# A change to a kernel

A Trainium2 kernel in raw Bass. Each change is traced through the code before it is run; then its result is given, and at the end why.

## The inputs

From the reference program:

~~~python
D_MODEL = 1024
BATCH = 1
SEQ = 4096
DEPTH = 1
HEAD_DIM = 64
SB_WIDTH = D_MODEL // 2
SB_HEADS = SB_WIDTH // HEAD_DIM
LRU_WIDTH = D_MODEL // 4
LRU_BLOCKS = LRU_WIDTH // HEAD_DIM
XA_WIDTH = D_MODEL // 4
XA_HEADS = XA_WIDTH // HEAD_DIM
D_MIX = SB_WIDTH + LRU_WIDTH + XA_WIDTH
N_MEM = 256
CONV_WIDTH = 4
LRU_C = 8.0
Q_BLOCK = 128
EPS = 1e-6
IN_SPLITS = (SB_WIDTH, SB_WIDTH, SB_WIDTH, SB_WIDTH, LRU_WIDTH, LRU_WIDTH, XA_WIDTH, XA_WIDTH)
D_IN = 4 * SB_WIDTH + 2 * LRU_WIDTH + 2 * XA_WIDTH
kernel_name = 'hymba_style_stickbreak_rglru_memxattn'
_drawn_inputs = setup_inputs
def setup_inputs(seed: int = 0) -> dict:
    key = jax.random.key(seed)
    ks = jax.random.split(key, 20)
    f32 = jnp.float32
    def gain(k, shape):
        return 1.0 + 0.02 * jax.random.normal(k, shape, f32)
    u = jax.random.uniform(ks[12], (DEPTH, LRU_WIDTH), f32, minval=0.9, maxval=0.999)
    a0 = u ** (1.0 / LRU_C)
    return {
        'x': jax.random.normal(ks[0], (BATCH, SEQ, D_MODEL), f32),
        'mem': jax.random.normal(ks[1], (BATCH, N_MEM, D_MODEL), f32),
        'norm_g': gain(ks[2], (DEPTH, D_MODEL)),
        'w_in': jax.random.normal(ks[3], (DEPTH, D_MODEL, D_IN), f32) * D_MODEL ** -0.5,
        'sb_q_g': gain(ks[4], (DEPTH, HEAD_DIM)),
        'sb_k_g': gain(ks[5], (DEPTH, HEAD_DIM)),
        'conv_w': jax.random.normal(ks[6], (DEPTH, CONV_WIDTH, LRU_WIDTH), f32) * CONV_WIDTH ** -0.5,
        'conv_b': 0.01 * jax.random.normal(ks[7], (DEPTH, LRU_WIDTH), f32),
        'w_rg': jax.random.normal(ks[8], (DEPTH, LRU_BLOCKS, HEAD_DIM, HEAD_DIM), f32) * HEAD_DIM ** -0.5,
        'b_rg': 0.01 * jax.random.normal(ks[9], (DEPTH, LRU_WIDTH), f32),
        'w_ig': jax.random.normal(ks[10], (DEPTH, LRU_BLOCKS, HEAD_DIM, HEAD_DIM), f32) * HEAD_DIM ** -0.5,
        'b_ig': 0.01 * jax.random.normal(ks[11], (DEPTH, LRU_WIDTH), f32),
        'lru_lambda': jnp.log(a0) - jnp.log1p(-a0),
        'xa_q_g': gain(ks[13], (DEPTH, HEAD_DIM)),
        'xa_k_g': gain(ks[14], (DEPTH, HEAD_DIM)),
        'mem_g': gain(ks[15], (DEPTH, D_MODEL)),
        'w_mem_kv': jax.random.normal(ks[16], (DEPTH, D_MODEL, 2 * XA_WIDTH), f32) * D_MODEL ** -0.5,
        'w_out': jax.random.normal(ks[17], (DEPTH, D_MIX, D_MODEL), f32) * D_MIX ** -0.5,
    }
def setup_inputs(seed=0):
    import zlib
    import numpy as np
    out = dict(_drawn_inputs(seed))
    spreads = {}
    factors = {'norm_g': 5.681,
     'sb_q_g': 8.0,
     'sb_k_g': 8.0,
     'conv_b': 12.635,
     'b_rg': 64.0,
     'b_ig': 64.0,
     'xa_q_g': 8.0,
     'xa_k_g': 8.0,
     'mem_g': 8.0}
    for name, (base, spread) in spreads.items():
        noise = np.random.default_rng([zlib.crc32(name.encode()), seed]).standard_normal(out[name].shape)
        drawn = base * np.exp(spread * noise) if base else spread * noise
        out[name] = __import__('jax').numpy.asarray(drawn.astype(out[name].dtype))
    for name, factor in factors.items():
        out[name] = (out[name] * factor).astype(out[name].dtype)
    return out
~~~

## The kernel

This version passes the check below. Parts that the changes do not touch are left out, as marked.

~~~python
from contextlib import ExitStack
import numpy as np
import concourse.bass as bass
from concourse import mybir
F32 = mybir.dt.float32
F16 = mybir.dt.float16
BF16 = mybir.dt.bfloat16
I32 = mybir.dt.int32
U32 = mybir.dt.uint32
ALU = mybir.AluOpType
ACT = mybir.ActivationFunctionType
AX = mybir.AxisListType
RMAX = bass.bass_isa.ReduceOp.max
P = 128
# ... lines 15 to 17 left out
WTOP = 2.0 ** 14
# ... lines 19 to 21 left out
QTOP = 2.0 ** 11
def hybrid_layer(nc, x, x_turned, mem, w_in_g, w_out_g, w_kv_v, per_partition, gain_rows, gate_blocks, out):
    S, D = x.shape[1], x.shape[2]
    NT = S // P
    KD = D // P
    GC = 512
    HD = 64
    HS = D // 2 // HD
    HX = D // 4 // HD
    NM = mem.shape[1]
    MT = NM // P
    LW = D // 4
    LH = LW // P
    TAPS = 4
    KT = 2
    ZSCALE = HD ** -0.5
    HALF = P // 2
    HW = P
    SEG = HW + 1
    HB = HS // 2
    G_Q, G_K, G_V, G_SG, G_LRU, G_XA = range(6)
    ORDER = [G_Q, G_K, G_XA, G_LRU, G_SG, G_V]
    OC = D // GC
    x_t = x[0].rearrange("(t p) d -> t p d", p=P)
    out_t = out[0].rearrange("(t p) d -> t p d", p=P)
# ... lines 47 to 54 left out
    with ctx:
# ... lines 56 to 65 left out
        wo_pair = sb("wo_pair", [P, OC, 2, KD, GC], F16)
        fail_g = sb("fail_and_take", [P, HS * SEG + HS * HW + HX * NM + 2 * GC])
        fail = fail_g[:, 0:HS * SEG].rearrange("p (h s) -> p h s", s=SEG)
        take = fail_g[:, HS * SEG:HS * SEG + HS * HW].rearrange("p (h s) -> p h s", s=HW)
        at = HS * SEG + HS * HW
# ... lines 71 to 73 left out
        xy = sb("xy", [P, D])
# ... lines 75 to 79 left out
        x_res = spare[:, KD * GC - D:KD * GC]
        y_hi = sb("y_hi", [P, KD, P], F16)
        y_lo = sb("y_lo", [P, KD, P], F16)
# ... lines 83 to 85 left out
        lx_raw = sb("lx_raw", [P, LW])
        v_sb = sb("v_sb", [P, 2, 2, GC], F16)
        k_t = sb("k_t", [P, 2, 2, HS // 2, HALF + P], F16)
        q_t = sb("q_t", [P, 2, HS // 2, P], F16)
        xq_t = sb("xq_t", [P, 2, HX // 2, P], F16)
        gate = sb("gate", [P, 2, D])
        turned = sb("turned", [P, 2, 2 * HB, P], F16)
        squares = turned[:, 0, :, :].rearrange("p c t -> p (c t)").bitcast(F32)
        mk_t = sb("mk_t", [P, 2, HX // 2, NM], F16)
        mv_pair = sb("mv_pair", [P, 2, MT, HX * HD], F16)
# ... lines 96 to 104 left out
        halves = spare[:, 0:D].bitcast(F16).rearrange("p (a c) -> p a c", a=2)
        y_halves = spare[:, D:2 * D].bitcast(F16).rearrange("p (a c) -> p a c", a=2)
        xq_halves = spare[:, 2 * D:2 * D + LW].bitcast(F16).rearrange("p (a c) -> p a c", a=2)
        rs_diag = spare[:, 2 * D + LW:2 * D + LW + P]
        h_sb = spare[:, KD * GC - D - LW:KD * GC - D].rearrange("p (h t) -> p h t", t=P)
        ident = sb("ident", [P, P])
# ... lines 111 to 116 left out
        at = 2 * KD + LH * TAPS
# ... lines 118 to 125 left out
        near_scale = few(2)
        past_scale = few(2)
# ... lines 128 to 150 left out
        carry = sb("carry", [P, 2, HS])
# ... lines 152 to 154 left out
        left = few(HS)
# ... lines 156 to 165 left out
        y_top = few(1)
        y_un = sb("y_un", [P, 2, OC])
# ... lines 168 to 185 left out
        bank = [ctx.enter_context(nc.psum_tensor(f"bank{i}", [P, GC], F32)) for i in range(8)]
        PROJ = bank[0:2]
        SCORE = bank[2:4]
        TURN = bank[4:6]
        SMALL = bank[6]
# ... lines 191 to 200 left out
        out_done = [sem(f"out_done{c}") for c in range(OC)]
        qk_turned = sem("qk_turned")
        w_turned = sem("w_turned")
        p_turned = sem("p_turned")
        y_turned = sem("y_turned")
# ... lines 206 to 208 left out
        stored = sem("stored")
        kept = {k: sem(k + "_kept") for k in ("q", "k", "v", "gate", "carry")}
        seen_made = sem("seen_made")
        masks_copied = sem("masks_copied")
# ... lines 213 to 221 left out
        zeroed = sem("zeroed")
# ... lines 223 to 246 left out
        mv_made = sem("mv_made")
        passed = sem("passed")
        alone = ("Pool", "SP")
        def have(eng, signal, tile, each=1, short=0, ahead_of_loop=False):
            if not isinstance(tile, int) or tile >= 0:
                eng.wait_ge(signal, each * (tile + 1) - short)
                if ahead_of_loop or (not isinstance(tile, int) and eng.engine.name in alone):
                    eng.sem_inc(passed, 1)
        def have_dma(eng, signal, tile):
            have(eng, signal, tile, 16)
# ... lines 257 to 264 left out
        def have_turned(eng, signal, tile):
            have(eng, signal, tile, 32)
        def stages(n):
# ... lines 268 to 273 stand in the diff
            with eng.Fori(1, NT // 2 - 1) as pair:
                body(2 * pair, 0)
# ... lines 276 to 309 left out
        def _(sp):
# ... lines 311 to 330 left out
            def keep(name, dst, src, tile, ready):
                for signal in ready:
                    have(sp, signal, tile)
# ... lines 334 to 348 stand in the diff
                if B:
                    have_dma(sp, kept["q"], n - 2)
# ... lines 351 to 356 left out
                if X and not (isinstance(n, int) and n < 0):
                    have(sp, s["y_low"], n - 2)
                    have(sp, s["x_sq"], n)
                    sp.dma_start(xy[:, :], x_t[n + 1]).then_inc(x_loaded, 16)
                    have(sp, s["x_lo_done"], n)
                    sp.dma_start(x_t32[:, :, :], x_turned[n + 1]).then_inc(xt_loaded, 16)
                if isinstance(n, int) and n == 0:
                    for c in range(4, CH):
                        load_chunk(c)
# ... lines 366 to 380 stand in the diff
                    have_dma(sp, kept["q"], n - 1)
# ... lines 382 to 397 left out
                if A:
# ... lines 399 to 402 left out
                    have(sp, s["heads"], n - 1)
                    have_dma(sp, v_back_old, n - 1)
# ... lines 405 to 414 stand in the diff
                                 (carry[:, 0, :], carry_kept[i]), (x_res, out_t[i])):
                    sp.dma_start(dst, src).then_inc(far_loaded, 16)
                with sp.Fori(0, n_steps) as j:
                    key = nc.s_assert_within(i - 1 - j, 0, NT - 2)
                    sp.dma_start(k_t[:, 0, :, :, HALF:], k_kept[key]).then_inc(far_kv, 16)
# ... lines 420 to 422 left out
                sp.dma_start(out_t[i], x_res).then_inc(far_stored, 16)
# ... lines 424 to 426 left out
        def _(pool):
# ... lines 428 to 432 left out
            def band_masks():
                pool.wait_ge(zeroed, 2)
                by_head = restart[:, :].rearrange("p (h s) -> p h s", s=SEG)
                pool.memset(by_head[:, :, HW:SEG], 1.0)
                pool.affine_select(out=by_head[:, :, HALF:HW], in_=by_head[:, :, HALF:HW], compare_op=ALU.is_gt, fill=1.0,
                                   base=0, pattern=[[0, HB], [-1, HALF]], channel_multiplier=1)
                pool.affine_select(out=seen[:, :], in_=seen[:, :], compare_op=ALU.is_gt, fill=0.0, base=0,
                                   pattern=[[-1, HALF]], channel_multiplier=1).then_inc(seen_made, 1)
            def memory_rows():
                pool.wait_ge(m_sq, MT)
                pool.tensor_scalar(rs_m[:, 0:MT], ss_m[:, 0:MT], 1.0 / D, EPS, ALU.mult, ALU.add).then_inc(m_mid, 1)
                pool.wait_ge(m_mid, 1)
                pool.tensor_tensor(rs_m[:, 0:MT], rs_m[:, 0:MT], mhalf_c[:, :].to_broadcast([P, MT]), ALU.pow
                                   ).then_inc(m_rs, 1)
            def memory_heads():
                pool.wait_ge(m_kv_sum, MT)
                pool.tensor_scalar(rs_m[:, :], ss_m[:, :], 1.0 / HD, EPS, ALU.mult, ALU.add).then_inc(m_mid, 1)
                pool.wait_ge(m_mid, 2)
                pool.tensor_tensor(rs_m[:, :], rs_m[:, :], mhalf_c[:, :].to_broadcast([P, MT * HX]), ALU.pow
                                   ).then_inc(m_rs, 1)
# ... lines 453 to 468 stand in the diff
                        pool.wait_ge(w_step, GAIN_STEPS)
                    pool.tensor_tensor(k_raw[:, :, :], k_raw[:, :, :], k_gain[:, :].unsqueeze(1).to_broadcast([P, HS, HD]),
# ... lines 471 to 473 left out
                    pool.tensor_scalar(rs[:, :], ss[:, :], 1.0 / HD, EPS, ALU.mult, ALU.add).then_inc(s["rs_mid"], 1)
# ... lines 475 to 477 left out
                if isinstance(n, int) and n == 1:
                    pool.wait_ge(w_lo, CH)
                    pool.memset(h_sb, 0.0).then_inc(zeroed, 1)
                    pool.wait_ge(zeroed, 4)
                if B:
                    have(pool, s["gates_read"], n - 1)
                    have(pool, s["conv"], n - 1, TAPS)
                    pool.tensor_tensor(in_g[:, :, :], in_g[:, :, :], xc[:, :, :], ALU.mult).then_inc(s["ui_done"], 1)
# ... lines 486 to 491 stand in the diff
                    pool.tensor_scalar(rs_x[:, :], ss_x[:, :], 1.0 / D / XTOP ** 2, EPS / XTOP ** 2, ALU.mult, ALU.add
# ... lines 493 to 495 left out
                if first:
                    memory_heads()
                    pool.wait_ge(w_sum, CH)
                    pool.memset(k_t[:, 0, :, :, 0:HALF], 0.0).then_inc(zeroed, 1)
# ... lines 500 to 506 left out
        def _(act):
            def memory_rows():
                act.wait_ge(mem_loaded, 16)
                for m in range(MT):
                    act.activation(mem_t[:, 0:D // NM, :].rearrange("p k m -> p (k m)"), mem_raw[:, m, :], ACT.Square,
                                   accum_out=ss_m[:, m:m + 1]).then_inc(m_sq, 1)
                    act.wait_ge(m_sq, m + 1)
# ... lines 514 to 534 left out
            def chunk_high(c, part=None):
# ... lines 536 to 543 left out
                for i, ks in enumerate(pieces(c)):
                    if part not in (None, i):
                        continue
                    dst = w_pair[:, ORDER[c], 0, ks, :] if c < 6 else wo_pair[:, c - 6, 0, ks, :]
                    factor = g_scaled[:, c % 2, i:i + 1] if c < 6 else g_scaled[:, c % 2, 0:1]
                    act.activation(dst, stage[STAGE[c]][:, ks, :], ACT.Copy, scale=factor).then_inc(w_hi, 1)
# ... lines 550 to 554 left out
            def body(n, p):
# ... lines 556 to 567 stand in the diff
                    last.then_inc(s["k_halo"], 1)
                if A:
# ... lines 570 to 572 left out
                    act.activation(q_raw[:, :, :], PROJ[0][:, :].rearrange("p (h d) -> p h d", d=HD), ACT.Copy,
                                   scale=unscale[:, G_Q:G_Q + 1])
                    act.activation(squares, PROJ[0][:, :], ACT.Square, scale=unscale[:, G_Q:G_Q + 1]
                                   ).then_inc(s["q_read"], 1)
# ... lines 577 to 591 stand in the diff
                    act.activation(k_raw[:, :, :], PROJ[1][:, :].rearrange("p (h d) -> p h d", d=HD), ACT.Copy,
                                   scale=unscale[:, G_K:G_K + 1])
# ... lines 594 to 602 left out
                if A:
# ... lines 604 to 607 left out
                    act.activation(xq_raw[:, :, :], PROJ[0][:, 0:HX * HD].rearrange("p (h d) -> p h d", d=HD), ACT.Copy,
                                   scale=u)
                    act.activation(squares[:, 0:HX * HD], PROJ[0][:, 0:HX * HD], ACT.Square, scale=u)
                    act.activation(gate[:, p, D - HX * HD:D], PROJ[0][:, HX * HD:GC], ACT.Sigmoid, scale=u
                                   ).then_inc(s["xa_read"], 1)
# ... lines 613 to 623 stand in the diff
                    if isinstance(n, int) and n == 1:
                        act.wait_ge(mv_made, 2)
                    for g, (dst, bias) in enumerate(((rec_g, brg), (in_g, big))):
                        for h in range(LH):
                            at = (g * LH + h) * P
                            last = act.activation(dst[:, h, :], SMALL[:, at:at + P], ACT.Sigmoid, bias=bias[:, h:h + 1])
                    last.then_inc(s["gates_read"], 1)
# ... lines 631 to 681 left out
                if B:
                    have(act, s["p_done"], n - 1)
# ... lines 684 to 689 stand in the diff
                    if not isinstance(n, int) or n:
                        have_dma(act, v_back_old, n - 2)
# ... lines 692 to 697 stand in the diff
                        have(act, proj_done[5], n)
                    act.activation(x_hi[:, :, :], x_t32[:, :, :], ACT.Copy).then_inc(s["x_hi_done"], 1)
# ... lines 700 to 735 left out
        def _(dve):
# ... lines 737 to 889 left out
            def body(n, p):
                X, A, B, C = stages(n)
                q = 1 - p
                first = isinstance(n, int) and n == 0
# ... lines 894 to 898 left out
                if first:
# ... lines 900 to 902 left out
                    chunk_factor(1)
# ... lines 904 to 921 stand in the diff
                                last = dve.tensor_scalar(xc[:, h, :], tap, cw[:, h, 0:1], cb[:, h:h + 1], ALU.mult, ALU.add)
                            else:
# ... lines 924 to 929 stand in the diff
                    have(dve, signal, n)
# ... lines 931 to 949 stand in the diff
                    if isinstance(n, int) and n < 0:
                        dve.wait_ge(ident_moved, 32)
                    dve.tensor_scalar(diagonal_of(n + 1), ident[:, :], rs_x[:, :], None, ALU.mult).then_inc(s["x_diag"], 1)
                def scale_rows():
                    have(dve, s["x_wide"], n + 1)
                    have_dma(dve, xt_loaded, n + 1)
                    dve.tensor_tensor(x_t32[:, :, :], x_t32[:, :, :],
                                      SMALL[:, 0:P].unsqueeze(1).to_broadcast([P, KD, P]), ALU.mult
                                      ).then_inc(s["x_scaled"], 1)
                def silu(signal, done, src, cols, group):
                    have(dve, signal, n)
                    dve.scalar_tensor_tensor(gate[:, p, cols], src, unscale[:, group:group + 1], gate[:, p, cols],
                                             ALU.mult, ALU.mult).then_inc(done, 1)
# ... lines 963 to 968 left out
                if A:
                    head_sums(s["k_read"], s["k_sum"], HS, HS)
# ... lines 971 to 991 stand in the diff
                    lru_rate()
                if B:
                    have(dve, s["xa_scores"], n - 1)
                    for odd in range(2):
                        last = dve.tensor_reduce(mx[:, odd::2], SCORE[odd][:, :].rearrange("p (h s) -> p h s", s=NM),
                                                 AX.X, ALU.max)
# ... lines 998 to 1003 stand in the diff
                    for raw, at, heads in ((q_raw, 0, HS), (k_raw, HS, HS), (xq_raw, 2 * HS, HX)):
# ... lines 1005 to 1018 left out
                if A:
                    silu(s["lru_read"], s["gate_l"], PROJ[1][:, LW:GC], slice(D // 2, D // 2 + LW), G_LRU)
                    have(dve, s["qk_high"], n)
                    for raw, high, low in zip((q_raw, k_raw, xq_raw), halves_of_heads(n, 0), halves_of_heads(n, 1)):
                        scale = QTOP if raw is not k_raw else gain_inv[:, 0:1]
# ... lines 1024 to 1049 left out
                if B:
# ... lines 1051 to 1055 left out
                                             ALU.mult, ALU.mult).then_inc(s["gx_done"], 1)
# ... lines 1057 to 1062 stand in the diff
                                             ALU.mult, ALU.subtract).then_inc(s["v_read"], 1)
# ... lines 1064 to 1072 left out
                if C:
                    have(dve, out_done[0], n - 2)
# ... lines 1075 to 1083 stand in the diff
                    if X:
# ... lines 1085 to 1088 left out
                    dve.tensor_tensor(xy[:, GC + LW:D], SMALL[:, 0:HX * HD], gate[:, q, GC + LW:D], ALU.mult
                                      ).then_inc(s["y_mixed"], 1)
# ... lines 1091 to 1094 left out
                if B:
# ... lines 1096 to 1105 left out
                    dve.reciprocal(y_inv[:, :], y_exp[:, :]).then_inc(s["y_steps"], 1)
# ... lines 1107 to 1117 stand in the diff
            gain_scales()
            steps(dve, body)
            dve.wait_ge(s["left_done"], NT)
            dve.tensor_reduce(left_max[:, :], left[:, :], AX.X, ALU.max).then_inc(left_top, 1)
# ... lines 1122 to 1184 left out
        def _(pe):
# ... lines 1186 to 1202 left out
            def memory_product(m, part):
                pe.wait_ge(kv_loaded, 16)
                pe.wait_ge(m_evac, MT)
# ... lines 1206 to 1210 left out
            def memory_keys_turn():
                pe.wait_ge(m_kv_norm, 1)
# ... lines 1213 to 1224 stand in the diff
                static = isinstance(n, int)
                def project(c, free):
# ... lines 1227 to 1229 left out
                        pe.wait_ge(w_lo, c + 1)
# ... lines 1231 to 1236 stand in the diff
                    chunk_wide(1)
# ... lines 1238 to 1240 left out
                project(0, [(s["gate_sb"], n - 1), (s["out0_read"], n - 3)])
# ... lines 1242 to 1269 stand in the diff
                    chunk_wide(3)
# ... lines 1271 to 1274 left out
                if B:
                    have(pe, s["sig"], n - 1)
                    for c in range(HX // 2):
                        for a, b in ((0, 0), (0, 1), (1, 0)):
                            for odd in range(2):
                                r = slice(odd * HD, (odd + 1) * HD)
                                last = pe.matmul(SCORE[odd][:, c * NM:(c + 1) * NM], xq_t[r, a, c, :], mk_t[r, b, c, :],
# ... lines 1282 to 1287 stand in the diff
                        for h in range(LH):
                            at = (g * LH + h) * P
# ... lines 1290 to 1295 left out
                def spread_rows():
# ... lines 1297 to 1299 left out
                    pe.matmul(SMALL[:, 0:P], ones[:, :], diagonal_of(n + 1), start=True, stop=True).then_inc(s["x_wide"], 1)
                if static and n == 0:
                    spread_rows()
                project(4, [(s["gate_x"], n)])
# ... lines 1304 to 1311 stand in the diff
                    for h in range(HS):
                        cols = slice(h * HD, (h + 1) * HD)
                        for hi_lo, part in ((0, 0), (0, 1), (1, 0)):
                            for top, v in ((0, v_back), (HALF, v_sb)):
# ... lines 1316 to 1321 stand in the diff
                if static and n == 0:
# ... lines 1323 to 1354 stand in the diff
                with pe.Fori(0, n_steps) as j:
# ... lines 1356 to 1369 left out
                    for h in range(HS):
                        cols = slice(h * HD, (h + 1) * HD)
# ... lines 1372 to 1432 left out
~~~

## The check

Each version is built for the chip and then run in the instruction-level simulator with its race detector on. The run must end, and the outputs must be finite and agree with the reference within bounds. A version can fail by a data race, a semaphore race, a deadlock, NaN or inf, wrong values, a read of memory that it has not written, or a refusal by the build. The simulator fills memory that was never written with NaN and refuses most reads of bytes that still belong to an earlier tile.

## Change 1, to the kernel above

~~~diff
--- before.py
+++ after.py
@@ -268,6 +268,8 @@
             if not isinstance(n, int):
                 return True, True, True, True
             return tuple(0 <= n + d < NT for d in (1, 0, -1, -2))
+        def near_end(n):
+            return tuple(isinstance(n, int) and n == at for at in (NT - 1, NT, NT + 1))
         def steps(eng, body):
             for n in (-1, 0, 1):
                 body(n, n % 2)
@@ -334,15 +336,31 @@
                 sp.dma_start(dst[tile], src).then_inc(kept[name], 16)
             def turn(dst, src, signal):
                 sp.dma_start(dst, src, transpose=True).then_inc(signal, 16)
+            def store(tile):
+                have(sp, s["out_ready"], tile)
+                sp.dma_start(out_t[tile], x_res).then_inc(stored, 16)
+                have_dma(sp, stored, tile)
             def body(n, p):
                 X, A, B, C = stages(n)
+                last, after, end = near_end(n)
                 q = 1 - p
+                def weights_turned(d):
+                    have(sp, s["w_high"], n - d)
+                    have(sp, s["heads"], n - d - 1)
+                    have(sp, s["mixed"], n - d - 1)
+                    if A:
+                        have(sp, s["xq_sum"], n)
+                    turn(turned[:, 0], halves[:, 0, :], w_turned)
+                    have(sp, s["w_low"], n - d)
+                    turn(turned[:, 1], halves[:, 1, :], w_turned)
                 if C:
                     have(sp, s["y_high"], n - 2)
                     have(sp, out_done[1], n - 3)
                     turn(y_hi[:, :, :], y_halves[:, 0, :], y_turned)
                     have(sp, s["y_low"], n - 2)
                     turn(y_lo[:, :, :], y_halves[:, 1, :], y_turned)
+                    if after or end:
+                        store(n - 3)
                     if isinstance(n, int) and n == 2:
                         sp.wait_ge(w_lo, CH)
                     sp.dma_start(x_res, x_t[n - 2]).then_inc(res_loaded, 16)
@@ -366,15 +384,8 @@
                     sp.wait_ge(seen_made, 1)
                     sp.dma_start(seen[HALF:P, :], seen[0:HALF, :]).then_inc(masks_copied, 16)
                     sp.dma_start(restart[HALF:P, :], restart[0:HALF, :]).then_inc(masks_copied, 16)
-                if B:
-                    have(sp, s["w_high"], n - 1)
-                    have(sp, s["heads"], n - 2)
-                    have(sp, s["mixed"], n - 2)
-                    if A:
-                        have(sp, s["xq_sum"], n)
-                    turn(turned[:, 0], halves[:, 0, :], w_turned)
-                    have(sp, s["w_low"], n - 1)
-                    turn(turned[:, 1], halves[:, 1, :], w_turned)
+                if B and not after:
+                    weights_turned(1)
                 if A:
                     if isinstance(n, int) and n == 0:
                         sp.wait_ge(w_sum, CH)
@@ -405,10 +416,10 @@
                     have_dma(sp, v_back_new, n - 1)
                     sp.dma_start(v_back[HALF:P, p, :, :], v_sb[0:HALF, p, :, :]).then_inc(v_back_old, 16)
                     sp.dma_start(v_back[0:HALF, q, :, :], v_sb[HALF:P, p, :, :]).then_inc(v_back_new, 16)
-                if C:
-                    have(sp, s["out_ready"], n - 2)
-                    sp.dma_start(out_t[n - 2], x_res).then_inc(stored, 16)
-                    have_dma(sp, stored, n - 2)
+                if last:
+                    weights_turned(0)
+                if C and not (last or after):
+                    store(n - 2)
             steps(sp, body)
             def row(i, w, before, n_steps):
                 for dst, src in ((q_t[:, :, :, :], q_kept[i]), (gate[:, 0, 0:GC], gate_kept[i]),
@@ -453,16 +464,19 @@
             def body(n, p):
                 X, A, B, C = stages(n)
                 first = isinstance(n, int) and n == 0
-                if first:
-                    memory_rows()
-                    band_masks()
-                if B:
-                    if isinstance(n, int) and n == 1:
-                        pool.wait_ge(masks_copied, 32)
-                    have(pool, s["sig"], n - 1)
+                last, after, end = near_end(n)
+                def mask(d):
+                    have(pool, s["sig"], n - d)
                     pool.tensor_tensor(take[:, :, HALF:], take[:, :, HALF:],
                                        seen[:, :].unsqueeze(1).to_broadcast([P, HS, HALF]), ALU.mult
                                        ).then_inc(s["masked"], 1)
+                if first:
+                    memory_rows()
+                    band_masks()
+                if B and not after:
+                    if isinstance(n, int) and n == 1:
+                        pool.wait_ge(masks_copied, 32)
+                    mask(1)
                 if A:
                     have(pool, s["k_read"], n)
                     if isinstance(n, int) and n == 0:
@@ -486,6 +500,8 @@
                     have(pool, s["beta_done"], n - 1)
                     have(pool, s["ui_done"], n - 1)
                     pool.tensor_tensor(in_g[:, :, :], in_g[:, :, :], beta[:, :, :], ALU.mult).then_inc(s["u_done"], 1)
+                if last:
+                    mask(0)
                 if X:
                     have(pool, s["x_sq"], n + 1)
                     have(pool, s["x_diag"], n)
@@ -556,12 +572,25 @@
                 X, A, B, C = stages(n)
                 q = 1 - p
                 first = isinstance(n, int) and n == 0
+                last_one, after, end = near_end(n)
+                def sigmoids(d):
+                    have(act, s["scores"], n - d)
+                    for odd in range(2):
+                        z = SCORE[odd][:, :].rearrange("p (h s) -> p h s", s=HW)
+                        act.activation(fail[:, odd::2, 0:HW], z, ACT.Sigmoid, scale=past_scale[:, 0:1])
+                        last = act.activation(take[:, odd::2, :], z, ACT.Sigmoid, scale=near_scale[:, 0:1])
+                    last.then_inc(s["sig"], 1)
+                def weights_high(d):
+                    have(act, s["w"], n - d)
+                    have_turned(act, p_turned, n - d - 1)
+                    act.activation(halves[:, 0, :], take[:, :, :].rearrange("p h s -> p (h s)"), ACT.Copy, scale=WTOP
+                                   ).then_inc(s["w_high"], 1)
                 if first:
                     chunk_sum(1)
                     chunk_high(0)
                     chunk_high(1)
                     chunk_sum(2)
-                if B:
+                if B and not after:
                     have(act, qk_turned, n - 1, 96)
                     for part in range(2):
                         last = act.activation(k_t[:, p, part, :, 0:HALF], k_t[:, q, part, :, P:], ACT.Copy)
@@ -577,15 +606,10 @@
                 if first:
                     chunk_sum(3)
                     chunk_high(2)
-                if B:
+                if B and not after:
                     if isinstance(n, int) and n == 1:
                         act.wait_ge(fail_ones, 1)
-                    have(act, s["scores"], n - 1)
-                    for odd in range(2):
-                        z = SCORE[odd][:, :].rearrange("p (h s) -> p h s", s=HW)
-                        act.activation(fail[:, odd::2, 0:HW], z, ACT.Sigmoid, scale=past_scale[:, 0:1])
-                        last = act.activation(take[:, odd::2, :], z, ACT.Sigmoid, scale=near_scale[:, 0:1])
-                    last.then_inc(s["sig"], 1)
+                    sigmoids(1)
                 if A:
                     have(act, proj_done[1], n)
                     have(act, s["q_sum"], n)
@@ -613,11 +637,8 @@
                 if first:
                     chunk_sum(5)
                     chunk_high(4)
-                if B:
-                    have(act, s["w"], n - 1)
-                    have_turned(act, p_turned, n - 2)
-                    act.activation(halves[:, 0, :], take[:, :, :].rearrange("p h s -> p (h s)"), ACT.Copy, scale=WTOP
-                                   ).then_inc(s["w_high"], 1)
+                if B and not after:
+                    weights_high(1)
                 if B:
                     have(act, s["gates_done"], n - 1)
                     have(act, s["h_done"], n - 2)
@@ -684,6 +705,9 @@
                     have_turned(act, w_turned, n - 1)
                     act.activation(halves[:, 0, :], probs[:, :, :].rearrange("p h m -> p (h m)"), ACT.Copy, scale=WTOP
                                    ).then_inc(s["p_high"], 1)
+                if last_one:
+                    have(act, s["w_low"], n - 1)
+                    sigmoids(0)
                 if A:
                     have(act, proj_done[5], n)
                     have(act, s["heads"], n - 1)
@@ -692,6 +716,8 @@
                         have_dma(act, v_back_new, n - 2)
                     have_dma(act, kept["v"], n - 1)
                     act.activation(v_sb[:, p, 0, :], PROJ[1][:, :], ACT.Copy, scale=VDOWN).then_inc(s["v_hi"], 1)
+                if last_one:
+                    weights_high(0)
                 if X:
                     have(act, s["x_scaled"], n + 1)
                     if A:
@@ -904,18 +930,19 @@
                     chunk_low(1)
                     chunk_top(2)
                     chunk_rows(2)
-                if B:
-                    have(dve, s["turned_lx"], n - 1)
+                last_one, after, end = near_end(n)
+                def convolution(d):
+                    have(dve, s["turned_lx"], n - d)
                     dve.tensor_copy(conv_in[:, :, 0:TAPS - 1], conv_in[:, :, P:P + TAPS - 1]).then_inc(s["halo"], 1)
-                    have(dve, s["halo"], n - 1)
+                    have(dve, s["halo"], n - d)
                     dve.tensor_copy(conv_in[:, :, TAPS - 1:], SMALL[:, 2 * P:4 * P].rearrange("p (h t) -> p h t", t=P)
                                     ).then_inc(s["lx_evac"], 1)
-                    have(dve, s["lx_evac"], n - 1)
+                    have(dve, s["lx_evac"], n - d)
                     if isinstance(n, int) and n == 1:
                         dve.wait_ge(qk_turned, 96)
                     for j in range(TAPS):
                         if j:
-                            have(dve, s["conv"], n - 1, TAPS, TAPS - j)
+                            have(dve, s["conv"], n - d, TAPS, TAPS - j)
                         for h in range(LH):
                             tap = conv_in[:, h, j:j + P]
                             if j == 0:
@@ -924,6 +951,8 @@
                                 last = dve.scalar_tensor_tensor(xc[:, h, :], tap, cw[:, h, j:j + 1], xc[:, h, :],
                                                                 ALU.mult, ALU.add)
                         last.then_inc(s["conv"], 1)
+                if B and not after:
+                    convolution(1)
                     if isinstance(n, int) and n == 1:
                         memory_values_split()
                 def head_sums(signal, done, at, heads):
@@ -931,19 +960,39 @@
                     dve.tensor_reduce(ss[:, at:at + heads],
                                       squares[:, 0:heads * HD].rearrange("p (h d) -> p h d", d=HD), AX.X, ALU.add
                                       ).then_inc(done, 1)
-                def stick():
+                def stick(d):
                     if isinstance(n, int) and n == 1:
                         dve.wait_ge(masks_copied, 32)
-                    have(dve, s["masked"], n - 1)
+                    have(dve, s["masked"], n - d)
                     for half in range(2):
                         flat = fail_g[:, half * HB * SEG:(half + 1) * HB * SEG][:, ::-1]
                         last = dve.tensor_tensor_scan(flat, flat, restart[:, ::-1], 1.0, ALU.mult, ALU.max)
                     last.then_inc(s["scan"], 1)
-                    have(dve, s["scan"], n - 1)
-                    have_dma(dve, kept["carry"], n - 2)
-                    dve.tensor_copy(carry[:, q, :], fail[:, :, 0])
+                    have(dve, s["scan"], n - d)
+                    have_dma(dve, kept["carry"], n - d - 1)
+                    now = carry[:, (p, q)[d], :]
+                    dve.tensor_copy(now, fail[:, :, 0])
                     dve.tensor_tensor(take[:, :, :], take[:, :, :], fail[:, :, 1:SEG], ALU.mult
                                       ).then_inc(s["w"], 1)
+                    if isinstance(n, int) and n == 1:
+                        dve.memset(left[:, :], 0.0).then_inc(s["left_done"], 1)
+                    else:
+                        have(dve, s["w"], n - d)
+                        have(dve, s["left_done"], n - d - 1)
+                        dve.tensor_tensor(left[:, :], left[:, :], now, ALU.max).then_inc(s["left_done"], 1)
+                def weights_low(d):
+                    have(dve, s["w_high"], n - d)
+                    dve.scalar_tensor_tensor(halves[:, 1, :], take[:, :, :].rearrange("p h s -> p (h s)"), WTOP,
+                                             halves[:, 0, :], ALU.mult, ALU.subtract).then_inc(s["w_low"], 1)
+                def second_half(tile, parity):
+                    have(dve, out_done[1], tile)
+                    dve.scalar_tensor_tensor(x_res[:, GC:D], PROJ[1][:, :], y_un[:, parity, 1:2], x_res[:, GC:D],
+                                             ALU.mult, ALU.add).then_inc(s["out_ready"], 1)
+                def mix_low(d):
+                    have(dve, s["y_high"], n - d)
+                    have(dve, s["y_factor"], n - d)
+                    dve.scalar_tensor_tensor(y_halves[:, 1, :], xy[:, :], y_top[:, :], y_halves[:, 0, :],
+                                             ALU.mult, ALU.subtract).then_inc(s["y_low"], 1)
                 def row_diagonal():
                     have(dve, s["x_rs"], n + 1)
                     have(dve, s["x_wide"], n)
@@ -971,21 +1020,13 @@
                 if first:
                     next_chunk(3)
                     lru_start()
-                if B:
-                    stick()
-                    if isinstance(n, int) and n == 1:
-                        dve.memset(left[:, :], 0.0).then_inc(s["left_done"], 1)
-                    else:
-                        have(dve, s["w"], n - 1)
-                        have(dve, s["left_done"], n - 2)
-                        dve.tensor_tensor(left[:, :], left[:, :], carry[:, q, :], ALU.max).then_inc(s["left_done"], 1)
+                if B and not after:
+                    stick(1)
                 if A:
                     head_sums(s["xa_read"], s["xq_sum"], 2 * HS, HX)
                     silu(s["xa_read"], s["gate_x"], PROJ[0][:, HX * HD:GC], slice(D - HX * HD, D), G_XA)
-                if B:
-                    have(dve, s["w_high"], n - 1)
-                    dve.scalar_tensor_tensor(halves[:, 1, :], take[:, :, :].rearrange("p h s -> p (h s)"), WTOP,
-                                             halves[:, 0, :], ALU.mult, ALU.subtract).then_inc(s["w_low"], 1)
+                if B and not after:
+                    weights_low(1)
                 if first:
                     next_chunk(4)
                 if isinstance(n, int) and n == 1:
@@ -998,6 +1039,9 @@
                     last.then_inc(s["mx_done"], 1)
                     have(dve, s["mx_done"], n - 1)
                     dve.tensor_scalar(neg_mx[:, :], mx[:, :], past_scale[:, 1:2], None, ALU.mult).then_inc(s["neg_done"], 1)
+                if after:
+                    mix_low(2)
+                    second_half(n - 3, q)
                 if A:
                     have(dve, s["rs_done"], n)
                     have(dve, s["k_gained"], n)
@@ -1057,6 +1101,9 @@
                     have(dve, s["p_high"], n - 1)
                     dve.scalar_tensor_tensor(halves[:, 1, :], probs[:, :, :].rearrange("p h m -> p (h m)"), WTOP,
                                              halves[:, 0, :], ALU.mult, ALU.subtract).then_inc(s["p_low"], 1)
+                if last_one:
+                    convolution(0)
+                    stick(0)
                 if A:
                     have(dve, s["v_hi"], n)
                     dve.scalar_tensor_tensor(v_sb[:, p, 1, :], PROJ[1][:, :], VDOWN, v_sb[:, p, 0, :],
@@ -1075,9 +1122,10 @@
                     have_dma(dve, res_loaded, n - 2)
                     dve.scalar_tensor_tensor(x_res[:, 0:GC], PROJ[0][:, :], y_un[:, p, 0:1], x_res[:, 0:GC],
                                              ALU.mult, ALU.add).then_inc(s["out0_read"], 1)
-                    have(dve, out_done[1], n - 2)
-                    dve.scalar_tensor_tensor(x_res[:, GC:D], PROJ[1][:, :], y_un[:, p, 1:2], x_res[:, GC:D],
-                                             ALU.mult, ALU.add).then_inc(s["out_ready"], 1)
+                    if not (last_one or after):
+                        second_half(n - 2, p)
+                if last_one:
+                    weights_low(0)
                 if B:
                     have(dve, s["mixed"], n - 1)
                     have(dve, s["gx_done"], n - 1)
@@ -1107,11 +1155,10 @@
                     have(dve, s["y_steps"], n - 1, 4)
                     have(dve, s["y_high"], n - 2)
                     dve.tensor_scalar(y_top[:, :], y_inv[:, :], TOP, None, ALU.mult).then_inc(s["y_factor"], 1)
-                if B:
-                    have(dve, s["y_high"], n - 1)
-                    have(dve, s["y_factor"], n - 1)
-                    dve.scalar_tensor_tensor(y_halves[:, 1, :], xy[:, :], y_top[:, :], y_halves[:, 0, :],
-                                             ALU.mult, ALU.subtract).then_inc(s["y_low"], 1)
+                if B and not last_one:
+                    mix_low(1)
+                if after:
+                    second_half(n - 2, p)
             dve.memset(ident_rows, 0.0).then_inc(ident_rows_made, 1)
             dve.wait_ge(ident_rows_made, 1)
             dve.memset(gate[:, 1, 0:1], 1.0).then_inc(ident_rows_made, 1)
@@ -1213,12 +1260,13 @@
                 for c in range(MT * HX // 2):
                     last = pe.transpose(TURN[0][:, c * P:(c + 1) * P], mk_raw[:, c * P:(c + 1) * P], ident[:, :])
                 last.then_inc(m_turned, 1)
-            def pair_product(dst, hi, lo, pair, done):
-                for k in range(KD):
+            def pair_product(dst, hi, lo, pair, done, ks=range(KD)):
+                for k in ks:
                     pe.matmul(dst, hi[:, k, :], pair[:, 0, k, :], start=k == 0, stop=False)
                     pe.matmul(dst, hi[:, k, :], pair[:, 1, k, :], start=False, stop=False)
                     last = pe.matmul(dst, lo[:, k, :], pair[:, 0, k, :], start=False, stop=k == KD - 1)
-                last.then_inc(done, 1)
+                if k == KD - 1:
+                    last.then_inc(done, 1)
             def body(n, p):
                 X, A, B, C = stages(n)
                 q = 1 - p
@@ -1231,6 +1279,63 @@
                     for signal, tile in free:
                         have(pe, signal, tile)
                     pair_product(PROJ[c % 2][:, :], x_hi, x_lo, w_pair[:, ORDER[c]], proj_done[c])
+                last_one, after, end = near_end(n)
+                def near_scores(d):
+                    have(pe, s["lru_read"], n - d)
+                    have(pe, s["y_mixed"], n - 2)
+                    if d == 0:
+                        have(pe, s["gates_read"], n - 1)
+                    for c in range(LH):
+                        last = pe.transpose(SMALL[:, (2 + c) * P:(3 + c) * P], lx_raw[:, c * P:(c + 1) * P], ident[:, :])
+                    last.then_inc(s["turned_lx"], 1)
+                    if static and n == 1:
+                        pe.wait_ge(zeroed, 3)
+                    have(pe, qk_turned, n - d, 96)
+                    have(pe, s["k_halo"], n - d - 1)
+                    have(pe, s["p_done"], n - d - 1, ahead_of_loop=True)
+                    keys = k_t[:, (p, q)[d]]
+                    for c in range(HS // 2):
+                        for a, b in ((0, 0), (0, 1), (1, 0)):
+                            for top in (0, HALF):
+                                for odd in range(2):
+                                    r = slice(odd * HD, (odd + 1) * HD)
+                                    last = pe.matmul(SCORE[odd][top:top + HALF, c * HW:(c + 1) * HW],
+                                                     q_t[r, a, c, top:top + HALF], keys[r, b, c, top:top + HW],
+                                                     start=a + b == 0, stop=a == 1)
+                    last.then_inc(s["scores"], 1)
+                def out_first():
+                    have_turned(pe, y_turned, n - 2)
+                    if A:
+                        have(pe, s["gate_sb"], n)
+                    else:
+                        have(pe, s["out0_read"], n - 3)
+                    pair_product(PROJ[0][:, :], y_hi, y_lo, wo_pair[:, 0], out_done[0])
+                def out_second(ks=range(KD)):
+                    if A:
+                        have(pe, s["v_read"], n)
+                    elif 0 in ks:
+                        have(pe, s["out_ready"], n - 3)
+                    pair_product(PROJ[1][:, :], y_hi, y_lo, wo_pair[:, 1], out_done[1], ks)
+                def values_product():
+                    have_turned(pe, p_turned, n - 1)
+                    have(pe, s["gates_read"], n - 1)
+                    if static and n == 1:
+                        pe.wait_ge(mv_made, 2)
+                    if X:
+                        have(pe, s["x_scaled"], n + 1)
+                    if last_one:
+                        have(pe, s["lx_evac"], n)
+                    for h in range(HX):
+                        cols = slice(h * HD, (h + 1) * HD)
+                        for m in range(MT):
+                            hi, lo = turned[:, 0, MT * h + m, :], turned[:, 1, MT * h + m, :]
+                            pe.matmul(SMALL[:, cols], hi, mv_pair[:, 0, m, cols], start=m == 0, stop=False)
+                            pe.matmul(SMALL[:, cols], hi, mv_pair[:, 1, m, cols], start=False, stop=False)
+                            pe.matmul(SMALL[:, cols], lo, mv_pair[:, 0, m, cols], start=False, stop=m == MT - 1)
+                    have(pe, s["h_done"], n - 1)
+                    for h in range(LH):
+                        last = pe.transpose(SMALL[:, (2 + h) * P:(3 + h) * P], h_sb[:, h, :], ident[:, :])
+                    last.then_inc(s["mixed"], 1)
                 if static and n == 0:
                     memory_turn()
                     chunk_wide(0)
@@ -1242,28 +1347,10 @@
                 if static and n == 0:
                     memory_product(0, 0)
                     chunk_wide(2)
-                if B:
+                if B and not after:
                     if static and n == 1:
                         pe.wait_ge(m_evac, MT + 1)
-                    have(pe, s["lru_read"], n - 1)
-                    have(pe, s["y_mixed"], n - 2)
-                    for c in range(LH):
-                        last = pe.transpose(SMALL[:, (2 + c) * P:(3 + c) * P], lx_raw[:, c * P:(c + 1) * P], ident[:, :])
-                    last.then_inc(s["turned_lx"], 1)
-                    if static and n == 1:
-                        pe.wait_ge(zeroed, 3)
-                    have(pe, qk_turned, n - 1, 96)
-                    have(pe, s["k_halo"], n - 2)
-                    have(pe, s["p_done"], n - 2, ahead_of_loop=True)
-                    for c in range(HS // 2):
-                        for a, b in ((0, 0), (0, 1), (1, 0)):
-                            for top in (0, HALF):
-                                for odd in range(2):
-                                    r = slice(odd * HD, (odd + 1) * HD)
-                                    last = pe.matmul(SCORE[odd][top:top + HALF, c * HW:(c + 1) * HW],
-                                                     q_t[r, a, c, top:top + HALF], k_t[r, q, b, c, top:top + HW],
-                                                     start=a + b == 0, stop=a == 1)
-                    last.then_inc(s["scores"], 1)
+                    near_scores(1)
                 project(1, [(s["v_read"], n - 1), (s["out_ready"], n - 3)])
                 if static and n == 0:
                     memory_product(0, 1)
@@ -1282,6 +1369,8 @@
                                                  start=a + b == 0, stop=a == 1)
                     last.then_inc(s["xa_scores"], 1)
                     have(pe, s["conv"], n - 1, TAPS)
+                    if after:
+                        have(pe, s["y_mixed"], n - 2)
                     if static and n == 1:
                         pe.wait_ge(blocks_loaded, 16)
                     for g, by_head in enumerate((rg_blocks, ig_blocks)):
@@ -1304,8 +1393,12 @@
                 if static and n == 0:
                     chunk_wide(6)
                     values_wide()
+                if after:
+                    out_second(range(KD // 2, KD))
                 if B:
                     have_turned(pe, w_turned, n - 1)
+                    if after:
+                        have(pe, s["y_mixed"], n - 2)
                     have(pe, s["v_read"], n - 1)
                     have_dma(pe, v_back_old, n - 1)
                     have_dma(pe, v_back_new, n - 2)
@@ -1316,6 +1409,8 @@
                                 last = pe.matmul(HEADS[top:top + HALF, cols], turned[:, hi_lo, h, top:top + HALF],
                                                  v[:, q, part, cols], start=hi_lo + part == 0, stop=hi_lo == 1)
                     last.then_inc(s["heads"], 1)
+                if last_one:
+                    near_scores(0)
                 project(5, [(s["gate_l"], n)])
                 if X and not (static and n == 0):
                     spread_rows()
@@ -1323,32 +1418,13 @@
                     chunk_wide(7)
                     memory_keys_turn()
                 if C:
-                    have_turned(pe, y_turned, n - 2)
-                    if A:
-                        have(pe, s["gate_sb"], n)
-                    pair_product(PROJ[0][:, :], y_hi, y_lo, wo_pair[:, 0], out_done[0])
+                    out_first()
+                if last_one or after:
+                    values_product()
                 if C:
-                    if A:
-                        have(pe, s["v_read"], n)
-                    pair_product(PROJ[1][:, :], y_hi, y_lo, wo_pair[:, 1], out_done[1])
-                if B:
-                    have_turned(pe, p_turned, n - 1)
-                    have(pe, s["gates_read"], n - 1)
-                    if static and n == 1:
-                        pe.wait_ge(mv_made, 2)
-                    if X:
-                        have(pe, s["x_scaled"], n + 1)
-                    for h in range(HX):
-                        cols = slice(h * HD, (h + 1) * HD)
-                        for m in range(MT):
-                            hi, lo = turned[:, 0, MT * h + m, :], turned[:, 1, MT * h + m, :]
-                            pe.matmul(SMALL[:, cols], hi, mv_pair[:, 0, m, cols], start=m == 0, stop=False)
-                            pe.matmul(SMALL[:, cols], hi, mv_pair[:, 1, m, cols], start=False, stop=False)
-                            pe.matmul(SMALL[:, cols], lo, mv_pair[:, 0, m, cols], start=False, stop=m == MT - 1)
-                    have(pe, s["h_done"], n - 1)
-                    for h in range(LH):
-                        last = pe.transpose(SMALL[:, (2 + h) * P:(3 + h) * P], h_sb[:, h, :], ident[:, :])
-                    last.then_inc(s["mixed"], 1)
+                    out_second(range(KD // 2) if last_one else range(KD))
+                if B and not (last_one or after):
+                    values_product()
             steps(pe, body)
             def row(i, w, before, n_steps):
                 have(pe, far_loaded, w, 64, ahead_of_loop=True)
~~~

### Trace

1. Hunks in order.
 - `near_end`: static flags for n = 31, 32, 33 (NT = 32).
 - SP: `store`, `weights_turned(d)`; x_res stores of tiles 29 and 30 move; turned and halves for tile 31 move to n = 31.
 - Pool: `mask(d)` on take, tile 31 at n = 31.
 - Act: `sigmoids(d)`, `weights_high(d)` on fail, take, halves, SCORE; no halo copy at n = 32.
 - DVE: `convolution`, `stick`, `weights_low`, `second_half`, `mix_low` on conv_in, xc, SMALL, carry, left, y_halves, x_res, PROJ[1].
 - PE: `pair_product` takes ks; `near_scores(d)`, `out_first`, `out_second(ks)`, `values_product` on SMALL, SCORE, PROJ.

2. Early and middle trips. At n = 1 and in the Fori all flags are False, so every call has d = 1. `have(pe, s["k_halo"], n - d - 1)` gives n-2 as before, `keys = k_t[:, (p, q)[d]]` gives q, and `now = carry[:, (p, q)[d], :]` gives q. The order of instructions there is unchanged. With the default ks the loop ends on k = 7 and increments `done`.

3. SCORE at n = 31. PE issues near scores 30, memory scores 30, heads 30, then `near_scores(0)`. Can tile 31 overwrite memory scores still being read? It waits for `p_done` at 30, and the exponentials behind p_done follow the maxima. At n = 32 the memory scores wait for `sig` at 31, raised by `sigmoids(0)`. Closed.

4. Keys at n = 31. k_halo is raised once per n from 1, so it stands at 31 after Act's copy at n = 31. The wait for index 30 asks for 31: exactly the copy into parity 1. `qk_turned` asks 96 × 32 and covers q_t, xq_t and k_t of tile 31. At n = 32 the halo copy is gone, and no later near score needs it.

5. SMALL at n = 31. The lx transposes write columns 256:512. The previous user is gates 30, covering all 512 columns; `if d == 0: have(pe, s["gates_read"], n - 1)` orders it. DVE reads under `turned_lx`. `values_product` then waits `lx_evac` at 31, which asks for 32, reached only by `convolution(0)`. At n = 32 gates 31 overwrite the mixed tile 30, behind the added `y_mixed` 30. HEADS also gains that wait, which the removed near-score block used to give. Closed.

6. fail and take. `sigmoids(0)` waits `w_low` 30. DVE issued stick(1), the carry copy and the left update before that, and `take` is last read by weights_low(1). Pool mask(0) waits sig 31; stick(0) waits masked 31. carry writes index 1, the parity of 31, after `kept["carry"]` 30. left_done asks 31 and stick(1) gave 31; stick(0) makes it 32, matching `dve.wait_ge(s["left_done"], NT)`.

7. Does the carry wait close a cycle with SP? The SP line keeping carry 30 is left out. If it stood behind a wait for v_read 31, which DVE raises after stick(0), there would be a hang. The printed v_back block is followed directly by the final `if C` of the old code, so the keep lies earlier, in the unseen lines. No printed line shows a cycle.

8. xc at n = 31. `convolution(0)` overwrites xc of tile 30. PE's gate matmuls precede the transposes; the Trainium skill's TensorE page says matmuls complete in program order, and gates_read 30 confirms them. Pool's `in_g` × xc (ui_done 30) must also be finished. That order would come from DVE waiting for u_done before its recurrence; those DVE lines are left out, in either 1024 to 1049 or 1064 to 1072. If the recurrence sat in the second place, xc could race. This stays the main uncertainty.

9. halves and turned. `weights_high(0)` waits w 31 and both p_turned of tile 30, so both halves are free; weights_low(0) follows w_high 31. SP waits w_high 31, heads 30, mixed 30 and xq_sum 31 before turning into turned, which also holds squares. At n = 32 p_high waits w_turned 31. Both transposes stay on SP, so no second transposing stream arises.

10. Circular waits at n = 31. near_scores(0) needs lru_read 31, qk_turned 31, p_done 30 and gates_read 30, all issued before DVE reaches convolution(0) or Act reaches sigmoids(0). project(5) follows on PE, then v_hi on Act, then v_read on DVE. values_product needs lx_evac 31 and h_done 30, neither of which needs PE to go past it in the printed lines. out_second then waits v_read 31. DVE's weights_low(0) waits w_high 31, placed in Act after v_hi. SP's v copies wait for v_read, then weights_turned(0). No cycle shows.

11. Split product. At n = 31 ks 0..3 start with start=True at k = 0 and leave k = 3, so no increment. At n = 32 ks 4..7 carry start=False, finish with stop and raise out_done[1] to 30. Does anything write PROJ[1] between? near scores are off at n = 32 (`if B and not after`), and `project` belongs to A tiles, whose products stop (whether `project` tests A is in a left-out line). Gates use SMALL and memory scores use SCORE. The has_written bits remain. y_hi is overwritten by SP only after `have(sp, out_done[1], n - 3)`, index 29; y_lo turns after it. Closed.

12. Output order at n = 32. DVE: mix_low(2) for tile 30, with y_high 30 and y_factor 30 raised at n = 31, before xy and y_top are rewritten. Then second_half(29, q): q = 1, and tile 29 used p = 1 at n = 31. It waits out_done[1] 29, and PE's path to it needs sig 31, conv 31 and y_mixed 30, all earlier. SP turns y for tile 30, stores 29, loads x_res 30; DVE waits res_loaded 30. second_half(30, p = 0) ends n = 32. PE's full out_second waits out_ready 29.

13. At n = 33 SP turns tile 31 after y_low 31, which `if B and not last_one: mix_low(1)` raised at n = 32. It stores 30, loads 31, and the final store(31) follows second_half(31, 1). out_ready and stored both reach 32. PROJ[0] waits out0_read 30, PROJ[1] out_ready 30. At n = 31 y_low 30 is missing, but the printed SP wait for y_low in X is off there.

14. Names: `last` is a flag in SP and Pool, `last_one` elsewhere; nested helpers keep their own `last`. No printed line rebinds the flag before its use. Operands are the old ones, so engine legality is unchanged.

15. Weighing. Counts, parities and bank orders agree at n = 31, 32 and 33. The riskiest new access among printed lines is the lx transpose into SMALL at n = 31, closed by `gates_read` before it and `lx_evac` 31 after it. What remains is xc against Pool's read, then the place of the carry keep, both resting on lines left out. The forecast is a pass, with a data race as the likeliest failure.

Verdict before the run: it passes the check (chance of passing: 78 in 100).

### Result

The version passed the check. It also gave the right result on a Trainium2 chip.

## Why change 1 passed

A near version failed with a data race:

~~~text
PsumBankConflict: PSUM bank conflict (core 0): PE WRITE(bank6) and the earlier DVE READ(bank6) both use PSUM bank 6, partitions 0-31, and nothing orders them: the earlier instruction is DVE instruction #1905 and engine PE is only synchronized with DVE instructions through #1903.
Prior Instruction I-2565 : DVE TensorCopy wait:S[t_halo]>=32 out=[dt.float32@conv_in_set+3:[[262, 128], [131, 2], [1, 128]]] in=[dt.float32@bank6_set+256:[[512, 128], [1, 256]]]  update:S[t_lx_evac]++1
[cut]
~~~

From that version to this one:

~~~diff
--- before.py
+++ after.py
@@ -1324,4 +1324,6 @@
                     if X:
                         have(pe, s["x_scaled"], n + 1)
+                    if last_one:
+                        have(pe, s["lx_evac"], n)
                     for h in range(HX):
                         cols = slice(h * HD, (h + 1) * HD)
@@ -1332,6 +1334,4 @@
                             pe.matmul(SMALL[:, cols], lo, mv_pair[:, 0, m, cols], start=False, stop=m == MT - 1)
                     have(pe, s["h_done"], n - 1)
-                    if last_one:
-                        have(pe, s["lx_evac"], n)
                     for h in range(LH):
                         last = pe.transpose(SMALL[:, (2 + h) * P:(3 + h) * P], h_sb[:, h, :], ident[:, :])
~~~

The easiest place to break was PSUM bank 6, `SMALL`, at n = 31. There `near_scores(0)` transposes `lx_raw` into columns 256:512, and `convolution(0)` copies them out on DVE. The next PE writes to the same bank, after `project(5)` and `out_first` on other banks, are the value matmuls of `values_product`, in columns 0:256. The columns are disjoint, so a check by address finds no fault.

The PSUM page of the Trainium skill states the deciding rule: two engines must not access one bank and quadrant at the same time, even at disjoint columns. The message applies it too, naming bank 6, partitions 0-31.

The passing version puts `have(pe, s["lx_evac"], n)` before the first value matmul. For n = 31 it asks for 32, the count after the copy of tile 31.

The near version had that wait after the value matmuls, ahead of the `h_sb` transposes only. Its message names the DVE TensorCopy with `S[t_halo]>=32` and input `bank6_set+256`, with PE synchronized through #1903 while the copy is #1905. The printed part of the message does not name the PE write by id. The value matmuls are the only PE writes to the bank between the two places of the wait, so the write is one of them. Before the change, the `conv` wait ahead of the gate matmuls, with TAPS, put PE behind that tile's copy before `values_product`.

The trace in hindsight. The forecast was right. Step 5 decided it: it names `lx_evac` at 31, asking for 32, and step 15 repeats it as the closing line. Neither says that the wait must stand before the matmuls on columns 0:256, because the whole bank is the unit; so the line was found but only part of its reason. Steps 7, 8, 10 and 11 rested partly on left-out lines: the place of the carry keep, the order of Pool's read of `xc`, the absence of a cycle, and the test of A in `project`. The simulator pass shows no fault from any of them in that run; the chip gave the right result separately.

To carry over. When a tile's transposes into a shared PSUM bank are moved ahead of another product in that bank, check that the wait for the other engine's read stands before the first matmul of the product, even if its columns are disjoint.
